# A change to a kernel

A Trainium2 kernel in raw Bass. Each change is traced through the code before it is run; then its result is given, and at the end why.

## The inputs

From the reference program:

~~~python
D_MODEL = 1024
BATCH = 1
SEQ = 256
DEPTH = 1
MEM_LEN = 256
MEM_HEADS = 4
MEM_HEAD_DIM = D_MODEL // MEM_HEADS
A_HEADS = 8
A_HEAD_DIM = 64
A_WIDTH = A_HEADS * A_HEAD_DIM
MOBA_BLOCK = 256
MOBA_TOPK = 3
B_HEADS = 4
B_QK_DIM = 64
B_V_DIM = 2 * B_QK_DIM
B_QK_WIDTH = B_HEADS * 2 * B_QK_DIM
B_WIDTH = B_HEADS * B_V_DIM
MIX_WIDTH = A_WIDTH + B_WIDTH
IN_WIDTH = 3 * A_WIDTH + 2 * B_QK_WIDTH + B_WIDTH
IN_SPLITS = [A_WIDTH, 2 * A_WIDTH, 3 * A_WIDTH, 3 * A_WIDTH + B_QK_WIDTH, 3 * A_WIDTH + 2 * B_QK_WIDTH]
N_ATT_HEADS = A_HEADS + B_HEADS
REL_BUCKETS = 32
REL_MAX_DIST = 128
D_FF = -(-8 * D_MODEL // (3 * 256)) * 256
Q_BLOCK = 128
EPS = 1e-6
NEG_INF = -1e30
DEPTH_2 = 2
HEAD_DIM = 64
ATTN_Q_HEADS = 8
ATTN_KV_HEADS = 2
ATTN_GROUP = ATTN_Q_HEADS // ATTN_KV_HEADS
WINDOW = 128
ATTN_BLOCK = 128
ROPE_THETA = 10000.0
ATTN_WIDTH = ATTN_Q_HEADS * HEAD_DIM
KV_WIDTH = ATTN_KV_HEADS * HEAD_DIM
CONV_WIDTH = D_MODEL // 2
SHORT_CONV_K = 3
GLA_HEADS = 4
def setup_inputs(seed=0):
    out = dict(first_inputs(seed))
    for name, value in second_inputs(seed + 1).items():
        if name != "x":
            out[name + "_2"] = value
    return out
def setup_inputs(seed=0):
    import zlib
    import numpy as np
    out = dict(_drawn_inputs(seed))
    spreads = {}
    factors = {'moba_out_g': 3.037,
     'diff_subln_g': 3.437,
     'cross_norm_g': 8.0,
     'mem_norm_g': 8.0,
     'ffn_norm_g': 3.022,
     'ffn_conv_b_2': 3.083,
     'ple_norm_2': 5.677,
     'hy_q_norm_2': 8.0,
     'hy_k_norm_2': 8.0,
     'gla_gate_bias_2': 2.961,
     'gla_o_norm_2': 3.019,
     'hy_sinks_2': 6.493}
    for name, (base, spread) in spreads.items():
        noise = np.random.default_rng([zlib.crc32(name.encode()), seed]).standard_normal(out[name].shape)
        drawn = base * np.exp(spread * noise) if base else spread * noise
        out[name] = __import__('jax').numpy.asarray(drawn.astype(out[name].dtype))
    for name, factor in factors.items():
        out[name] = (out[name] * factor).astype(out[name].dtype)
    return out
~~~

## The kernel

This version passes the check below. Parts that the changes do not touch are left out, as marked.

~~~python
from contextlib import ExitStack
import math
import numpy as np
import concourse.bass as bass
from concourse import mybir
F32 = mybir.dt.float32
F32R = mybir.dt.float32r
I32 = mybir.dt.int32
U8 = mybir.dt.uint8
ALU = mybir.AluOpType
ACT = mybir.ActivationFunctionType
AX_X = mybir.AxisListType.X
P = 128
T = 256
# ... lines 15 to 19 left out
U = 3
# ... lines 21 to 31 left out
ATT_HEADS = 12
LEVELS = (64, 32, 16, 8, 4, 2, 1)
PAIRS = FT // 2
# ... lines 35 to 42 stand in the diff
PCOL = {}
_n = 0
for _name, _rows in PARAMS:
# ... lines 46 to 52 left out
PHASES = [("w_in", 12, 12), ("w_ck", 4, 4), ("w_out", 4, 4), ("w_cq", 4, 4), ("w_cv", 4, 4), ("w_co", 4, 4),
          ("up0", FT, FT), ("down0", FT // 2, 0), ("hy_in", 9, 9), ("hy_out", 4, 4), ("ffn1", FT + PAIRS, FT),
# ... lines 55 to 57 left out
FIRST, COUNT, FIRST_OUT = {}, {}, {}
# ... lines 59 to 64 left out
DISTANCE = 112
# ... lines 66 to 83 left out
class Counts:
    def __init__(self, engine):
        self.engine, self.taken, self.sent = engine, {}, {}
        self.per_turn = {}
    def next(self, sem, events=1):
        self.taken[sem] = self.taken.get(sem, 0) + events
        return self.taken[sem]
    def one(self, sem):
        self.sent[sem] = self.sent.get(sem, 0) + 1
        return 1
# ... lines 94 to 122 left out
def program(nc, io, out):
    with ExitStack() as stack:
        place = {"at": (nc.sbuf_base + 31) // 32 * 32}
        def at(name, offset, shape, dtype=F32):
            return nc.alloc_sbuf_tensor_at(name, [P] + shape, dtype, offset=offset)
        def sb(name, shape, dtype=F32, size=None):
            offset = place["at"]
            nbytes = int(np.prod(shape)) * (1 if dtype == U8 else 4) if size is None else size
            place["at"] = offset + (nbytes + 31) // 32 * 32
            return at(name, offset, shape, dtype)
# ... lines 133 to 138 left out
        A_AT = place["at"]
        B_AT = A_AT + KT * 2 * T * 4 + ROOM
        place["at"] = B_AT + KT * 2 * T * 4 + ROOM
        def tiles_at(name, offset, tiles):
            first = offset % 32 // 4
            room = at(name, offset // 32 * 32, [tiles * T + 8], F32R)
            return room[:, first:first + tiles * T].rearrange("p (k t) -> p k t", t=T)
        def parts_at(name, offset):
            first = offset % 32 // 4
            room = at(name, offset // 32 * 32, [KT * 2 * T + 8], F32R)
            both = room[:, first:first + KT * 2 * T].rearrange("p (k a t) -> p k a t", a=2, t=T)
# ... lines 150 to 155 left out
        HY = parts_at("hy_both", A_AT + DISTANCE)
        HO = parts_at("ho_both", B_AT + DISTANCE)
        F1 = parts_at("f1_both", A_AT + DISTANCE)
        P1 = parts_at("p1_both", B_AT + DISTANCE)
        GLA = parts_at("gla_both", A_AT + DISTANCE)
# ... lines 161 to 168 stand in the diff
        rstd = sb("rstd", [T])
        rstd_mem = sb("rstd_mem", [T])
        rstd_tok = sb("rstd_tok", [TT])
        rstd_mem_tok = sb("rstd_mem_tok", [TT])
# ... lines 173 to 178 stand in the diff
        cos_t = sb("cos_t", [T])
        sin_t = sb("sin_t", [T])
        sinks = sb("sinks", [8])
        subln_g = sb("subln_g", [1])
        both_g = sb("both_g", [KT])
        neg_lam = sb("neg_lam", [1])
        lam_dot = sb("lam_dot", [2])
        lam_exp = sb("lam_exp", [2])
        row_max = sb("row_max", [2, 8])
        neg_max = sb("neg_max", [2, 8])
# ... lines 189 to 195 stand in the diff
        H = place["at"]
        H_SIZE = 52 * 1024 + 256
        TR = H + H_SIZE
        TR_SIZE = 17 * 1024 + 512
        assert TR + TR_SIZE <= nc.sbuf_usable_end, (TR + TR_SIZE, nc.sbuf_usable_end)
        KB = 1024
# ... lines 202 to 219 left out
        mem_t = at("mem_t", H + 44 * KB, [KT, T])
        q_mem = (at("q_mem_hi", H + 24 * KB, [KT, T], F32R), at("q_mem_lo", H, [KT, T], F32R))
        C = tuple(tiles_at(name, H + MOVED + offset * KB, KT) for name, offset in (("c_hi", 32), ("c_lo", 44)))
# ... lines 223 to 228 stand in the diff
        gate_act = at("gate_act", TR + 6 * KB, [U, T])
        hid = at("hid", TR + 9 * KB, [U, T])
# ... lines 231 to 286 left out
        G = [g_banks[:, i, :] for i in range(U)]
        D = [d_banks[:, i, :] for i in range(4)] + [g_banks[:, U, :]]
        UP = [[g_banks[:, 2 - 2 * u + other, :] for other in range(2)] for u in range(2)]
        STAT = 4
        bias_dram = nc.dram_tensor("bias_dram", (SKEW, ATT_HEADS * N_DIST), F32, kind="Internal").ap()
        def sem(name):
            return stack.enter_context(nc.semaphore(name))
        loaded = [sem(f"loaded{i}") for i in range(U)]
        hi_done, lo_done = sem("hi_done"), sem("lo_done")
        piece_loaded = [sem(f"piece_loaded{i}") for i in range(4)]
        piece_hi, piece_lo, got_table = sem("piece_hi"), sem("piece_lo"), sem("got_table")
        chunk_done, evicted = sem("chunk_done"), sem("evicted")
        full_dve, full_act = sem("full_dve"), sem("full_act")
        att_full, att_drained = sem("att_full"), sem("att_drained")
        drained_dve, drained_act = sem("drained_dve"), sem("drained_act")
        x_ready, x_gated = sem("x_ready"), sem("x_gated")
        x_hi_done, x_split = sem("x_hi_done"), sem("x_split")
        sq_done, sq_total, sq_for_pe, att_squared = sem("sq_done"), sem("sq_total"), sem("sq_for_pe"), sem("att_squared")
        mean_done, rough_done = sem("mean_done"), sem("rough_done")
        max_done, exp_done, probs_done = sem("max_done"), sem("exp_done"), sem("probs_done")
        mixed_ready = sem("mixed_ready")
        bank_hi = sem("bank_hi")
        lam_dots_done, lam_exp_done = sem("lam_dots_done"), sem("lam_exp_done")
        act_done, tap_done, conv_done = sem("act_done"), sem("tap_done"), sem("conv_done")
        hid_done, hid_hi_done, hid_split = sem("hid_done"), sem("hid_hi_done"), sem("hid_split")
        p_hi_done, p_split = sem("p_hi_done"), sem("p_split")
        angles_done, rope_done, qk_gained, qk_rotated, sink_done = (
            sem(s) for s in ("angles_done", "rope_done", "qk_gained", "qk_rotated", "sink_done"))
        bias_row = sem("bias_row")
        scales_ready, heads_squared = sem("scales_ready"), sem("heads_squared")
        level_read = sem("level_read")
        hy_half_lo = sem("hy_half_lo")
        lr_full, lr_hi_done, lr_split, o_squared = sem("lr_full"), sem("lr_hi_done"), sem("lr_split"), sem("o_squared")
        lr_ready, logit_done, soft_done, decay_done, expo_done, level_ready, gla_scores_done, silu_done = (
            sem(s) for s in ("lr_ready", "logit_done", "soft_done", "decay_done", "expo_done", "level_ready",
                             "gla_scores_done", "silu_done"))
# ... lines 323 to 329 stand in the diff
        cleared = sem("cleared")
        act_own, dve_own, pool_own = sem("act_own"), sem("dve_own"), sem("pool_own")
        def pcol(name, i=0):
# ... lines 333 to 336 left out
        def weights_of(part, c, slot, cols=slice(0, CHUNK)):
# ... lines 338 to 357 left out
        def score_bank(b, t):
            return b if t else (STAT, 0)[b]
# ... lines 360 to 364 left out
        ALL_TOKENS, TOKEN_HALVES, GATED = slice(0, T), (slice(0, P), slice(P, T)), 5
        COPIED_LEVELS, copied = (1, 2), {}
        FINEST = 3 * P // 2
        def finest_bank(t, pair):
# ... lines 369 to 374 stand in the diff
            return slice(i * n, (i + 1) * n)
        def piece_count(c, i):
            return i + 1 if c == 0 else PIECES[0] + i
        block = stack.enter_context(nc.Block())
        @block.sync
        def _(sp):
# ... lines 381 to 389 left out
            def stream(first, last):
                count.each(last - first, lambda i, im: load(i + first, (im + first) % U))
# ... lines 392 to 401 left out
            sp.dma_start(const[:], io["const"]).then_inc(got_const, 16)
# ... lines 403 to 423 left out
            sp.wait_ge(evicted, FIRST_OUT["hy_in"] + 2)
# ... lines 425 to 448 left out
        def _(pe):
# ... lines 450 to 455 left out
            def fill(b, last, full, drained):
                if last is not None:
                    last.then_inc(full, 1)
                due[drained] = due.get(drained, 0) + 1
                free_at[b] = (drained, due[drained])
                return free_at[b]
            def mm(out, lhsT, rhs, start=True, stop=True):
                return pe.matmul(out, lhsT, rhs, start=start, stop=stop, skip_group_check=True)
            def turn(out, src, n=P):
                return pe.transpose(out, src, ident[0:n, 0:n])
            def chunk(name, j, jm, moving, fresh=False, between=None, at_k=None, order=range(KT), in_d=None, half=None):
                c, n = j + FIRST[name], j + FIRST_OUT[name]
                slot, bank = (FIRST[name] + jm) % U, G[(FIRST_OUT[name] + jm) % U]
                pieces = PIECES[c] if isinstance(c, int) and c < len(PIECES) else 1
                if half is not None:
                    pe.wait_ge(half, 1)
                elif pieces == 1:
                    pe.wait_ge(lo_done, c + 1)
                if in_d is not None:
                    bank = D[in_d]
                    acquire(in_d)
                    free_at[in_d] = (evicted, n + 1)
                elif reused(n):
                    pe.wait_ge(evicted, n - (U - 1))
                for k in order:
                    if pieces > 1 and k == KT - KT // pieces:
                        pe.wait_ge(lo_done, c + 1)
                    elif pieces > 1 and k % (KT // pieces) == 0:
                        pe.wait_ge(piece_lo, piece_count(c, k // (KT // pieces)))
                    if half is not None and k == KT // 2:
                        pe.wait_ge(lo_done, c + 1)
                    if k == at_k:
                        between()
                    if fresh:
                        pe.wait_ge(x_split, count.next(x_split))
                    for f in range(2):
                        cols = slice(k * 2 * P + f * P, k * 2 * P + (f + 1) * P)
                        to = bank[:, f * T:(f + 1) * T]
                        mm(to, weights_of(w_hi, c, slot, cols), moving[0][:, k, :], k == order[0] and f == 0, False)
                        mm(to, weights_of(w_hi, c, slot, cols), moving[1][:, k, :], False, False)
                        last = mm(to, weights_of(w_lo, c, slot, cols), moving[0][:, k, :], False, k == order[-1])
                last.then_inc(chunk_done, 1)
# ... lines 498 to 532 left out
            def turn_scale(scale, evictions):
                pe.wait_ge(evicted, evictions)
                acquire(STAT)
                for t in range(TT):
                    last = turn(D[STAT][:, t * P:(t + 1) * P], scale[:, t * P:(t + 1) * P])
                fill(STAT, last, full_dve, drained_dve)
            def chunk_k(c, slot, moving, k0, first, final, to_x):
                pe.wait_ge(lo_done, c + 1)
                order = [(h, f) for f in range(KT) for h in range(2)] if final else [(h, f) for h in range(2) for f in range(KT)]
                for h, f in order:
                    if first and h == 0 and f % 2 == 0:
                        acquire(f // 2)
                    to = D[f // 2][:, (f % 2) * T:(f % 2 + 1) * T]
                    cols = slice(h * DM + f * P, h * DM + (f + 1) * P)
                    m_hi, m_lo = (tile_at(m, k0 + h) for m in moving)
                    mm(to, weights_of(w_hi, c, slot, cols), m_hi, first and h == 0 and f % 2 == 0, False)
                    mm(to, weights_of(w_hi, c, slot, cols), m_lo, False, False)
                    last = mm(to, weights_of(w_lo, c, slot, cols), m_hi, False, final and h == 1)
                    if final and h == 1 and f in (1, 3, 5) and to_x:
                        fill(f // 2, last, full_dve, x_ready)
# ... lines 553 to 562 stand in the diff
            def outputs(name, moving):
                def body(j, jm):
                    early = isinstance(j, int)
                    chunk(name, j, jm, moving, fresh=early and j == 0)
                    if early and j == 1:
                        norm_sum()
                count.each(COUNT[name], body)
            pe.wait_ge(still_ready, 1)
            for i in range(STILL_MATMULS):
                mm(D[1][:, 0:T], still[:, 0:P], still[:])
            for j in range(W_IN_Q):
                if j < 4:
                    chunk("w_in", j, j % U, IN, fresh=j == 0)
                else:
                    chunk_tokens("w_in", j, IN, j - 4)
                if j == 0:
                    pe.wait_ge(got_table, 16 * 2)
                    pe.wait_ge(masked_row, count.next(masked_row))
                    by_distance = mm(D[0][0:ATT_HEADS, 0:N_DIST], table[0:N_BUCKETS + 1, :], onehot[0:N_BUCKETS + 1, :])
# ... lines 582 to 587 stand in the diff
            def score_tiles(q, key, q0, t):
                keys, per_bank = (t + 1) * P, 2 if t else 4
                for pair in range(0, 4 if t else 2, 2):
                    for b in (pair, pair + 1):
                        acquire(score_bank(b, t))
                    for i in range(per_bank):
                        for b in (pair, pair + 1):
                            m, bank = maps_of(b, t)[i], score_bank(b, t)
                            half = slice((m % 2) * 64, (m % 2) * 64 + 64)
                            last = mm(D[bank][:, i * keys:(i + 1) * keys], q[half, q0 + m // 2, t * P:(t + 1) * P], key(m)[half, 0:keys])
                            if i == per_bank - 1:
                                fill(bank, last, full_dve, drained_dve)
            def weigh_values(heads, values, place_of, per_bank, probs, probs_t, full=full_act, drained=drained_act):
                turned = {}
                for step in range(heads // 2 + 1):
                    if step < heads // 2:
                        for h in (2 * step, 2 * step + 1):
# ... lines 605 to 608 left out
                            turned[h] = fill(b, last, full_act, drained_act)
                    if step >= 1:
# ... lines 611 to 620 left out
                        if pair[1] % per_bank == per_bank - 1:
                            fill(b, last, full, drained)
            def half_place(h):
                return D[2 + h // 4][(h % 2) * 64:(h % 2) * 64 + 64, (h // 2 % 2) * T:(h // 2 % 2 + 1) * T]
            chunk("w_in", W_IN_Q, W_IN_Q % U, IN)
            pe.wait_ge(evicted, W_IN_Q)
            score_tiles(qkv, lambda m: qkv[:, 4 + m // 2, :], 0, 1)
            chunk("w_in", 7, 7 % U, IN, between=lambda: score_tiles(qkv, lambda m: qkv[:, 4 + m // 2, :], 0, 0), at_k=3)
            for j in (8, 9):
                chunk("w_in", j, j % U, IN)
            pe.wait_ge(probs_done, count.next(probs_done))
            weigh_values(8, lambda t, h: v_tok[:, t, h * 64:(h + 1) * 64], half_place, 4, scores, probs_t)
            pe.wait_ge(evicted, 10)
            score_tiles(qkv, lambda m: qkv[:, 16 + m // 2, :], 12, 1)
# ... lines 635 to 642 stand in the diff
            pe.wait_ge(probs_done, count.next(probs_done, 2))
            def weigh_values_by_token():
                turned = {}
                for step in range(3):
                    if step < 2:
                        for h in (2 * step, 2 * step + 1):
# ... lines 649 to 652 left out
                            turned[h] = fill(b, last, full_act, drained_act)
                    if step >= 1:
                        for h in (2 * step - 2, 2 * step - 1):
# ... lines 656 to 659 left out
                            to, v = slice(h * P, (h + 1) * P), slice(512 + h * P, 512 + (h + 1) * P)
# ... lines 661 to 664 left out
                for b in (2, 3):
                    fill(b, None, None, drained_dve)
# ... lines 667 to 689 left out
            for h in range(4):
# ... lines 691 to 700 left out
                fill(h, last, full_dve, drained_dve)
            turned = {}
            def turn_probs(h):
# ... lines 704 to 709 left out
                turned[h] = fill(h % 2, last, full_act, drained_dve)
# ... lines 711 to 730 left out
            def ffn(moving):
                count.each(FT, gated_chunk)
                def body(j, jm):
                    pe.wait_ge(hid_split, count.next(hid_split, 2))
                    first, final = (isinstance(j, int) and j == end for end in (0, COUNT["down0"] - 1))
                    chunk_k(j + FIRST["down0"], (FIRST["down0"] + jm) % U, (hid_hi, hid_lo), j * 2, first, final, True)
                count.each(COUNT["down0"], body)
            def conv_ffn(layer, moving):
                name = f"ffn{layer}"
                assert (FIRST_OUT[name] - 1) % U == 0
                def up(p, u):
                    place = up_place(p, u)
# ... lines 743 to 764 left out
                def down(d):
                    place = down_place(d)
                    slot = (FIRST[name] + (place if isinstance(d, int) else 2 * LAG + 2)) % U
                    pe.wait_ge(hid_split, count.next(hid_split))
                    first, final = (isinstance(d, int) and d == end for end in (0, PAIRS - 1))
                    chunk_k(place + FIRST[name], slot, (hid_hi, hid_lo), d * 2, first, final, True)
# ... lines 771 to 776 left out
                count.each(PAIRS, body, unroll=1)
                free_at[STAT] = (evicted, FIRST_OUT[name] + 3)
                for d in range(PAIRS - LAG, PAIRS):
# ... lines 780 to 786 stand in the diff
            acquire(0)
            fill(0, mm(D[0][:, 0:T], half_ones, hy_rot[:, 4, :]), full_dve, mean_done)
            pe.wait_ge(hy_eps_done, 1)
            acquire(3)
            hy_v_turned = []
            def query_sums(t):
                tokens = slice(t * P, (t + 1) * P)
                mm(D[3][:, t * 8:(t + 1) * 8], hy_eps[0:1, tokens], ones[0:1, 0:8], t == 0, False)
# ... lines 795 to 797 left out
            def sums_and_values():
                fill(3, query_sums(1), full_dve, mean_done)
                pe.wait_ge(evicted, FIRST_OUT["hy_in"] + 3)
# ... lines 801 to 803 left out
                hy_v_turned.extend(fill(1, last, full_act, drained_act))
# ... lines 805 to 813 left out
                chunk("hy_in", j, j % U, HY, between=lambda: score_tiles(hy_qk, hy_key, 0, 0), at_k=3 if j == 6 else None)
# ... lines 815 to 817 left out
            def first_hy_out():
                c, bank = FIRST["hy_out"], D[0]
# ... lines 820 to 840 left out
            def embedding(layer, moving):
# ... lines 842 to 844 left out
                for b in range(4):
                    fill(b, None, None, drained_dve)
# ... lines 847 to 906 left out
            def gla_level(i):
                pe.wait_ge(level_ready, count.next(level_ready))
                for t in range(TT):
# ... lines 910 to 922 left out
                    for h in range(4):
                        k = gla_w[i % 2][:, h, cols]
                        if i in COPIED_LEVELS:
                            for start in range(0, P, 2 * n):
                                place = D[b][start:start + n, h * n:(h + 1) * n]
# ... lines 928 to 971 left out
        def _(act):
# ... lines 973 to 996 left out
            def squares(i, src, to=SQUARES, gain=None):
# ... lines 998 to 1188 left out
            def queries_and_keys(i):
                act.wait_ge(chunk_done, FIRST["hy_in"] + i + 1)
                bank = G[(FIRST_OUT["hy_in"] + i) % U]
# ... lines 1192 to 1256 left out
            def conv_ffn(layer, ple_moving):
# ... lines 1258 to 1260 left out
                def split_at(p, i):
                    place = up_place(p, i)
# ... lines 1263 to 1367 left out
            def values_out(j):
                act.wait_ge(chunk_done, FIRST["gla_in"] + j + 1)
                for t in range(TT):
                    bank = G[(j - 1 + t + FIRST_OUT["gla_in"]) % U]
# ... lines 1372 to 1433 left out
        def _(dve):
# ... lines 1435 to 1437 left out
            def add(out, a, b):
                return dve.tensor_tensor(out, a, b, ALU.add)
            def sub(out, a, b):
                return dve.tensor_tensor(out, a, b, ALU.subtract)
            def fused(out, a, scalar, b, op0, op1):
                return dve.scalar_tensor_tensor(out, a, scalar, b, op0, op1)
            def split_lo(c, slot):
# ... lines 1445 to 1447 left out
                sub(weights_of(w_lo, c, slot), raw[:, slot, :], weights_of(w_hi, c, slot).bitcast(F32)).then_inc(lo_done, 1)
# ... lines 1449 to 1453 left out
            def lo_parts(moving, first, src, gains=None):
                for f in range(len(src)):
                    dve.wait_ge(x_hi_done, count.next(x_hi_done))
                    hi, lo = moving[0][:, first + f, :].bitcast(F32), moving[1][:, first + f, :]
                    if gains is None:
                        sub(lo, src[f], hi).then_inc(x_split, 1)
                    else:
                        fused(lo, src[f], gains[f], hi, ALU.mult, ALU.subtract).then_inc(x_split, 1)
# ... lines 1462 to 1466 left out
            def mean(bank, features, width=T, m=mean_sq):
                dve.wait_ge(full_dve, count.next(full_dve))
                dve.tensor_scalar(m[:, 0:width], D[bank][:, 0:width], 1.0 / features, EPS, ALU.mult, ALU.add).then_inc(mean_done, count.one(mean_done))
            def refine(to, width=T, m=mean_sq, r=rough, n=newton):
                dve.wait_ge(rough_done, count.next(rough_done))
                m, r, n = m[:, 0:width], r[:, 0:width], n[:, 0:width]
                dve.wait_ge(mean_done, count.sent[mean_done])
                fused(n, m, -0.5, r, ALU.mult, ALU.mult).then_inc(dve_own, count.one(dve_own))
# ... lines 1475 to 1477 left out
                fused(to[:, 0:width], n, 1.5, r, ALU.add, ALU.mult).then_inc(dve_own, count.one(dve_own))
                dve.wait_ge(dve_own, count.sent[dve_own])
            def token_norm(to=rstd, bank=STAT):
                mean(bank, DM)
                refine(to)
            def add_squares(first, last, squares=SQUARES):
                for i in range(first, last):
                    dve.wait_ge(sq_done, count.next(sq_done))
                    if i > 1:
# ... lines 1487 to 1495 stand in the diff
                token_norm()
            def evict(name, j, jm, to, scale=rstd, split=True):
                mul(to, bank_of(name, j, jm), over(scale[:], 2)).then_inc(evicted, count.one(evicted))
                if split:
                    ahead(name, j, jm)
            def negate_max(s, t, cols, maps=8):
                dve.tensor_reduce(row_max[:, t, 0:maps], s[:, :, cols], AX_X, ALU.max).then_inc(dve_own, count.one(dve_own))
                dve.wait_ge(dve_own, count.sent[dve_own])
                dve.tensor_scalar(neg_max[:, t, 0:maps], row_max[:, t, 0:maps], -1.0, None, ALU.mult).then_inc(max_done, 1)
            def normalise(s, t, cols, width):
                return mul(s[:, :, cols], s[:, :, cols], along(row_rec[:, t, :], width))
            def residual(name, moving, gain, g0=0, split_first=True):
                for j in range(COUNT[name]):
                    pair = x[:, 2 * j:2 * j + 2, :]
                    dve.wait_ge(chunk_done, FIRST[name] + j + 1)
                    add(pair, pair, as_tiles(D[j][:])).then_inc(evicted, count.one(evicted))
# ... lines 1512 to 1521 left out
            def piece_to_lo(c, i):
# ... lines 1523 to 1528 left out
                sub(weights_of(w_lo, c, c, cols), raw[:, c, cols], weights_of(w_hi, c, c, cols).bitcast(F32)).then_inc(lo_done if last else piece_lo, 1)
            dve.memset(still[:], 0.0).then_inc(still_ready, 1)
# ... lines 1531 to 1539 left out
            def evict_tokens(name, j, to, scale):
                dve.wait_ge(chunk_done, j + FIRST[name] + 1)
                for t in range(TT):
                    bank = G[(j - 1 + t + FIRST_OUT[name]) % U]
                    dve.tensor_scalar(to[:, t, :], bank[:], scale[:, t:t + 1], None, ALU.mult).then_inc(evicted, count.one(evicted))
            def turned_scale(to):
                dve.wait_ge(full_dve, count.next(full_dve))
                dve.tensor_copy(to[:], D[STAT][:, 0:T:P]).then_inc(drained_dve, count.one(drained_dve))
# ... lines 1548 to 1557 left out
            for j in range(W_IN_Q):
                first_chunk(j)
                if j == 1:
# ... lines 1561 to 1563 left out
                    dve.tensor_reduce(lam_dot[:], lam_mul[:], AX_X, ALU.add).then_inc(lam_dots_done, 1)
                    dve.tensor_scalar(subln_g[:], pcol("diff_subln_g"), 1.0 - LAMBDA_INIT, None, ALU.mult).then_inc(dve_own, count.one(dve_own))
# ... lines 1566 to 1579 left out
            def score_tiles(s, bias, scale=QK_SCALE):
                for t, cols in ((1, TILE1), (0, TILE0)):
                    for b in range(4 if t else 2):
                        maps = maps_of(b, t)
                        dve.wait_ge(full_dve, count.next(full_dve))
                        fused(s[:, maps.start:maps.stop:2, cols], as_tiles(D[score_bank(b, t)][:], (t + 1) * P), scale,
                                        bias(maps, slice(0 if t else P, 2 * P)), ALU.mult, ALU.add).then_inc(drained_dve, count.one(drained_dve))
                    dve.wait_ge(drained_dve, count.sent[drained_dve])
                    yield t, cols
            def pair_lo(name, j, parts):
                dve.wait_ge(bank_hi, count.next(bank_hi))
                hi, lo = (flat(part[:, 2 * j:2 * j + 2, :]) for part in parts)
                sub(lo, G[(FIRST_OUT[name] + j) % U][:], hi.bitcast(F32)).then_inc(evicted, count.one(evicted))
            def values_lo(j):
                for t in range(TT):
                    dve.wait_ge(bank_hi, count.next(bank_hi))
                    hi, lo = (part[:, t, (j - 1) * 2 * P:(j + 1) * 2 * P] for part in mem_v)
                    bank = G[(j - 1 + t + FIRST_OUT["w_cv"]) % U]
                    fused(lo, bank[:], rstd_mem_tok[:, t:t + 1], hi.bitcast(F32), ALU.mult, ALU.subtract).then_inc(evicted, count.one(evicted))
            def probs_lo(h):
                dve.wait_ge(bank_hi, count.next(bank_hi))
                sub(probs_m[1][:, h, :], D[h % 2][:], probs_m[0][:, h, :].bitcast(F32)).then_inc(drained_dve, count.one(drained_dve))
# ... lines 1602 to 1615 left out
            normalise(scores, 0, TILE0, P).then_inc(probs_done, 1)
            evict("w_in", 8, 2, pair_at(qkv, 8))
            evict("w_in", 9, 0, pair_at(qkv, 9))
# ... lines 1619 to 1625 stand in the diff
                    ahead("w_in", 10, 1)
            dve.wait_ge(full_dve, count.next(full_dve))
            dve.tensor_scalar(mean_sq[:, 0:T], D[1][:, 0:T], 1.0 / (4 * P), EPS, ALU.mult, ALU.add).then_inc(dve_own, count.one(dve_own))
            dve.tensor_scalar(mean_sq[:, T:2 * T], D[1][:, T:2 * T], 1.0 / DM, EPS, ALU.mult, ALU.add).then_inc(mean_done, count.one(mean_done))
            for t, cols, width in ((1, TILE1, 2 * P), (0, TILE0, P)):
                reciprocals(t)
                second = row_rec[:, t, 1::2]
                dve.tensor_scalar(second, second, neg_lam[:, 0:1], None, ALU.mult).then_inc(dve_own, count.one(dve_own))
# ... lines 1634 to 1636 left out
                add(scores[:, 0:4, cols], scores[:, 0::2, cols], scores[:, 1::2, cols]).then_inc(probs_done, 1)
# ... lines 1638 to 1643 left out
            for t in range(TT):
                dve.wait_ge(heads_squared, t + 1)
                dve.tensor_reduce(o_square[:, t * 4:(t + 1) * 4], as_tiles(sq[:, t, :], P), AX_X, ALU.add).then_inc(dve_own, count.one(dve_own))
            dve.wait_ge(dve_own, count.sent[dve_own])
            dve.tensor_scalar(o_mean[:, 0:8], o_square[:, 0:8], 1.0 / P, EPS, ALU.mult, ALU.add).then_inc(mean_done, count.one(mean_done))
# ... lines 1649 to 1672 left out
            dve.wait_ge(full_dve, count.next(full_dve))
            dve.tensor_scalar(q_negated[:], D[STAT][:, 0:T:P], -0.0625, None, ALU.mult).then_inc(dve_own, count.one(dve_own))
            dve.tensor_scalar(q_scale[:], D[STAT][:, 0:T:P], 0.0625, None, ALU.mult).then_inc(drained_dve, count.one(drained_dve))
            pair_lo("w_cq", 3, q_mem)
            ahead("w_cq", 3, 0)
            for b in range(4):
                dve.wait_ge(full_dve, count.next(full_dve))
# ... lines 1680 to 1688 left out
            normalise(scores_mem, 0, slice(0, T), T).then_inc(probs_done, 1)
# ... lines 1690 to 1706 left out
            def from_down(chunks, moving, gain, g0=0, split_first=False):
                for b in range(4):
# ... lines 1709 to 1713 left out
                    add(pair, pair, as_tiles(D[b][:])).then_inc(x_ready, count.one(x_ready))
# ... lines 1715 to 1780 left out
            def hy_evict(j, scale=rstd_mem):
                evict("hy_in", j, j % U, hy[:, 2 * j:2 * j + 2, :], scale=scale, split=False)
# ... lines 1783 to 1789 stand in the diff
            dve.wait_ge(dve_own, count.sent[dve_own])
            dve.wait_ge(full_dve, count.next(full_dve))
            fused(hy_eps[:], D[2][:, 0:T], 64.0 * EPS / DM, hy_eps[:], ALU.mult, ALU.add).then_inc(hy_eps_done, 1)
            fused(mean_sq[:, 0:T], D[2][:, 0:T], 1.0 / DM, rstd[:], ALU.mult, ALU.mult).then_inc(dve_own, count.one(dve_own))
# ... lines 1794 to 1796 left out
            dve.tensor_scalar(mean_sq[:, 0:T], mean_sq[:, 0:T], EPS, None, ALU.add).then_inc(mean_done, count.one(mean_done))
# ... lines 1798 to 1800 left out
            ahead("hy_in", 2, 2)
# ... lines 1802 to 1804 left out
            mul(hy[:, 5, :], G[(FIRST_OUT["hy_in"] + 2) % U][:, T:2 * T], rstd_mem[:]).then_inc(evicted, count.one(evicted))
# ... lines 1806 to 1808 left out
            dve.wait_ge(full_dve, count.next(full_dve))
            add(hy_kmean[:], D[0][:, 0:T], hy_eps[:]).then_inc(mean_done, count.one(mean_done))
            ahead("hy_in", 3, 0)
            dve.wait_ge(full_dve, count.next(full_dve))
            dve.tensor_copy(hy_qmean[:], D[3][:, 0:TT * 8]).then_inc(mean_done, count.one(mean_done))
# ... lines 1814 to 1817 left out
            add(hy_qk[:], hy_cos[:], hy_swap[:]).then_inc(dve_own, count.one(dve_own))
            refine(hy_kmean, T, hy_kmean, hy_krough, hy_knewton)
            fused(hy_qk[:, 4, :], hy_qk[:, 4, :], 8.0, hy_kmean[:], ALU.mult, ALU.mult).then_inc(qk_rotated, count.one(qk_rotated))
# ... lines 1821 to 1825 left out
            for t, cols in score_tiles(hy_scores, lambda maps, c: over(window[:, c], len(maps)), 1.0):
# ... lines 1827 to 1832 left out
                dve.tensor_scalar(neg_max[:, t, :], row_max[:, t, :], -1.0, None, ALU.mult).then_inc(dve_own, count.one(dve_own))
                sub(hy_sink[:, t, :], sinks[:], row_max[:, t, :]).then_inc(max_done, 1)
            hy_evict(5, rstd_mem_sq)
            ahead("hy_in", 6, 0)
            for t, cols, width in ((1, TILE1, 2 * P), (0, TILE0, P)):
                dve.wait_ge(sink_done, count.next(sink_done))
                dve.wait_ge(exp_done, count.next(exp_done))
                add(row_sum[:, t, :], row_sum[:, t, :], hy_sink[:, t, :]).then_inc(dve_own, count.one(dve_own))
# ... lines 1841 to 1883 left out
            def conv_ffn(layer, ple_moving):
# ... lines 1885 to 1887 left out
                def split_at(p, i):
                    place = up_place(p, i)
# ... lines 1890 to 1973 left out
                def half_evict(f):
# ... lines 1975 to 1978 left out
                    bank = (G[(FIRST_OUT[gate] + 3) % U], D[STAT])[f]
# ... lines 1980 to 2014 left out
            def gla_evict(j, split=True):
                if j < 2:
                    bank = bank_of("gla_in", j, j % U).rearrange("p f (t c) -> p f t c", c=P)
# ... lines 2018 to 2148 left out
            dve.wait_ge(full_dve, count.next(full_dve))
# ... lines 2150 to 2153 left out
            def gate_head(h):
                if h != 1:
                    dve.wait_ge(silu_done, count.next(silu_done))
                dve.wait_ge(full_dve, count.next(full_dve))
# ... lines 2158 to 2161 left out
            dve.tensor_scalar(o_mean[:, 0:8], o_square[:, 0:8], 1.0 / (2 * P), EPS, ALU.mult, ALU.add).then_inc(mean_done, count.one(mean_done))
            dve.wait_ge(rough_done, count.next(rough_done))
            dve.wait_ge(mean_done, count.sent[mean_done])
            fused(o_newton, o_mean, -0.5, o_rough, ALU.mult, ALU.mult).then_inc(dve_own, count.one(dve_own))
# ... lines 2166 to 2168 left out
            fused(o_rstd, o_newton, 1.5, o_rough, ALU.add, ALU.mult).then_inc(scales_ready, 1)
# ... lines 2170 to 2183 left out
            first_half, second_half = slice(0, CHUNK // 2), slice(CHUNK // 2, CHUNK)
            sub(weights_of(w_lo, c, c % U, first_half), raw[:, c % U, first_half], weights_of(w_hi, c, c % U, first_half).bitcast(F32)).then_inc(dve_own, count.one(dve_own))
# ... lines 2186 to 2192 left out
            sub(weights_of(w_lo, c, c % U, second_half), raw[:, c % U, second_half], weights_of(w_hi, c, c % U, second_half).bitcast(F32)).then_inc(lo_done, 1)
            residual("gla_out", F2, "ffn_norm_2", KT)
            conv_ffn(2, P2)
        @block.gpsimd
        def _(pool):
# ... lines 2198 to 2203 stand in the diff
            pool.memset(gla_s[:], 0.0)
            pool.memset(restart, 1.0).then_inc(pool_own, 1)
            pool.wait_ge(pool_own, 1)
            pool.memset(restart[:, 0::64], 0.0).then_inc(cleared, 1)
def constants():
# ... lines 2209 to 2215 stand in the diff
    exponent = -np.arange(0, 64, 2, dtype=np.float32) / np.float32(64)
    c[:, C_FREQ] = np.power(np.float32(10000.0), exponent)[i % 32] * np.where(i % 64 < 32, -1.0, 1.0)
    dist = N_DIST - P - 1 - np.arange(N_DIST)
# ... lines 2219 to 2226 left out
    return {"const": c, "onehot": onehot, "level_mask": np.concatenate(masks, axis=1).astype(np.float32)}
# ... lines 2228 to 2285 left out
~~~

## The check

Each version is built for the chip and then run in the instruction-level simulator with its race detector on. The run must end, and the outputs must be finite and agree with the reference within bounds. A version can fail by a data race, a semaphore race, a deadlock, NaN or inf, wrong values, a read of memory that it has not written, or a refusal by the build. The simulator fills memory that was never written with NaN and refuses most reads of bytes that still belong to an earlier tile. The race detector takes semaphore waits and drains, with what follows from them, as order. Queue order serves between TensorE's matmuls and transposes, except in the row-tile case below; on another engine it does not order a compute instruction's write after an earlier compute instruction's read, whatever the distance. It also counts as data races, when nothing orders them, two engines on one PSUM bank and 32-partition quadrant, reads included; two matmuls from different row tiles of one tiling mode into one bank and quadrant; and two Pool instructions in which different Q7 cores both read or both write the same 16 partitions, the cores being counted from each operand's start partition. A wait on an engine's compute instruction covers its earlier compute instructions. Most reads of SBUF or PSUM bytes last written under another tensor's name are refused, padding included.

## Change 1, to the kernel above

~~~diff
--- before.py
+++ after.py
@@ -35,8 +35,8 @@
 LAG = 2
 LR_ROWS = 32
 UP_ROWS = LR_ROWS + 1
-C_IDENT, C_ONES, C_HALF, C_WIN, C_FREQ = 0, 128, 256, 384, 640
-N_CONST = 641
+C_IDENT, C_HALF, C_WIN, C_FREQ = 0, 128, 256, 512
+N_CONST = 513
 PARAMS = [("mix_norm_g", 8), ("moba_out_g", 4), ("diff_subln_g", 1), ("cross_norm_g", 8), ("mem_norm_g", 8),
           ("ffn_norm_g", 8), ("final_norm_g", 8), ("mix_norm_2", 16), ("ffn_norm_2", 16), ("ple_norm_2", 16),
           ("gla_o_norm_2", 2), ("gla_gate_bias_2", 4), ("hy_conv_w_2", 12), ("hy_q_norm_2", 1), ("hy_k_norm_2", 1)]
@@ -161,8 +161,11 @@
         GO = parts_at("go_both", B_AT + DISTANCE)
         F2 = parts_at("f2_both", A_AT + DISTANCE)
         P2 = parts_at("p2_both", B_AT + DISTANCE)
+        SQ_AT = place["at"]
         sq = sb("sq", [2, 2 * T])
         sq_sum = sb("sq_sum", [2 * T])
+        sq_r = at("sq_r", SQ_AT, [2 * T], F32R)
+        sq_sum_r = at("sq_sum_r", SQ_AT + 4 * 4 * T, [2 * T], F32R)
         mean_sq = sb("mean_sq", [2 * T])
         rough = sb("rough", [2 * T])
         newton = sb("newton", [2 * T])
@@ -173,6 +176,7 @@
         q_scale = sb("q_scale", [TT])
         q_negated = sb("q_negated", [TT])
         const = sb("const", [N_CONST])
+        ones_r = sb("ones_r", [P], F32R)
         level_mask = sb("level_mask", [len(LEVELS) + 1, P], U8)
         par = sb("par", [N_PCOLS])
         COS_AT = place["at"]
@@ -189,7 +193,7 @@
         row_sum = sb("row_sum", [2, 8])
         row_rec = sb("row_rec", [2, 8])
         ident = const[:, C_IDENT:C_IDENT + P]
-        ones = const[:, C_ONES:C_ONES + P]
+        ones = ones_r[:].bitcast(F32)
         half_ones = const[:, C_HALF:C_HALF + P]
         window = const[:, C_WIN:C_WIN + 2 * P]
         inv_freq = const[:, C_FREQ:C_FREQ + 1]
@@ -223,6 +227,7 @@
         scores_mem = at("scores_mem", H + 32 * KB, [8, T])
         hid_hi = tiles_at("hid_hi", H + MOVED, FT)
         gain_sq = at("gain_sq", H + 26 * KB, [4, 2 * T])
+        gain_sq_r = at("gain_sq_r", H + 26 * KB, [2 * T], F32R)
         hid_lo = tiles_at("hid_lo", H + MOVED + 22 * KB, FT)
         gated_z = at("gated_z", TR, [2, U, T])
         gate_z, up_z = gated_z[:, 0, :, :], gated_z[:, 1, :, :]
@@ -323,7 +328,7 @@
         got_x = [sem(f"got_x{i}") for i in range(KT // 2)]
         got_const, got_par, got_conv, got_mem, got_bias, got_small, got_rope, got_p, got_gla, got_swap, got_kswap = (sem(s) for s in (
             "got_const", "got_par", "got_conv", "got_mem", "got_bias", "got_small", "got_rope", "got_p", "got_gla", "got_swap", "got_kswap"))
-        still_ready = sem("still_ready")
+        still_ready, ones_ready = sem("still_ready"), sem("ones_ready")
         half_done, half_evicted = sem("half_done"), sem("half_evicted")
         hy_eps_done, conv_tapped, x_gained = sem("hy_eps_done"), sem("conv_tapped"), sem("x_gained")
         bias_stored, masked_row, out_stored = sem("bias_stored"), sem("masked_row"), sem("out_stored")
@@ -369,6 +374,7 @@
             return (2 * len(LEVELS) + 2 * t + pair) % 4
         TURN_BANKS = (0, 1, STAT)
         SQUARES = [sq_sum[:], sq[:, 0, :], sq[:, 1, :], newton[:]]
+        SUM_LO, SUM_HI = slice(0, T), slice(T, 2 * T)
         GAIN_SQUARES = [gain_sq[:, i, :] for i in range(KT // 2)]
         def piece(c, i):
             n = CHUNK // PIECES[c]
@@ -553,10 +559,13 @@
                 last.then_inc(chunk_done, 1)
                 if final and to_x:
                     fill(3, None, None, x_ready)
-            def norm_sum(squares=SQUARES, bank=STAT):
+            def sum_of(to, total, first=True):
+                mm(to, ones_r[:], total[:, SUM_HI], first, False)
+                return mm(to, ones_r[:], total[:, SUM_LO], False, True)
+            def norm_sum(total=sq_sum_r, bank=STAT):
                 pe.wait_ge(sq_total, count.next(sq_total))
                 acquire(bank)
-                fill(bank, mm(D[bank][:, 0:T], ones, squares[0][:, 0:T]), full_dve, mean_done)
+                fill(bank, sum_of(D[bank][:, 0:T], total), full_dve, mean_done)
             def gated_chunk(j, jm):
                 fresh, second = (isinstance(j, int) and j == i for i in range(2))
                 chunk("up0", j, jm, X0, fresh, between=norm_sum, at_k=KT // 2 if second else None)
@@ -582,6 +591,7 @@
                     fill(0, by_distance, full_act, drained_act)
                 if j == 1:
                     pe.wait_ge(got_const, 16)
+                    pe.wait_ge(ones_ready, 1)
                     norm_sum()
                 if j == 2:
                     turn_scale(rstd, 1)
@@ -635,8 +645,8 @@
             chunk_tokens("w_in", 10, IN, 0, between=lambda: score_tiles(qkv, lambda m: qkv[:, 16 + m // 2, :], 12, 0), at_k=3)
             pe.wait_ge(sq_total, count.next(sq_total, 2))
             acquire(1)
-            mm(D[1][:, 0:T], ones, sq[:, 0, 0:T])
-            fill(1, mm(D[1][:, T:2 * T], ones, sq_sum[:, 0:T]), full_dve, mean_done)
+            sum_of(D[1][:, 0:T], sq_r)
+            fill(1, sum_of(D[1][:, T:2 * T], sq_sum_r, False), full_dve, mean_done)
             chunk_tokens("w_in", 11, IN, 1)
             chunk("w_ck", 0, 0, MEM, fresh=True)
             pe.wait_ge(evicted, COUNT["w_in"])
@@ -780,7 +790,7 @@
                     down(d)
             ffn(X0)
             for j in range(4):
-                chunk("hy_in", j, j % U, HY, fresh=j == 0, between=lambda: norm_sum(GAIN_SQUARES, 2), at_k=3 if j == 2 else None)
+                chunk("hy_in", j, j % U, HY, fresh=j == 0, between=lambda: norm_sum(gain_sq_r, 2), at_k=3 if j == 2 else None)
                 if j == 1:
                     norm_sum()
             pe.wait_ge(sq_for_pe, count.next(sq_for_pe, 3))
@@ -1487,9 +1497,16 @@
                         dve.wait_ge(dve_own, count.sent[dve_own])
                     if i > 0:
                         add(squares[0], squares[0], squares[i]).then_inc(dve_own, count.one(dve_own))
-            def halve_squares(squares=SQUARES):
+            def halve_squares(squares=SQUARES, total=sq_sum_r):
                 dve.wait_ge(dve_own, count.sent[dve_own])
-                add(squares[0][:, 0:T], squares[0][:, 0:T], squares[0][:, T:2 * T]).then_inc(sq_total, 1)
+                round_sum(squares[0], total)
+            def round_sum(squares, rounded):
+                total, hi, lo = squares[:, 0:T], rounded[:, SUM_HI], rounded[:, SUM_LO]
+                add(total, total, squares[:, T:2 * T]).then_inc(dve_own, count.one(dve_own))
+                dve.wait_ge(dve_own, count.sent[dve_own])
+                dve.tensor_copy(hi, total).then_inc(dve_own, count.one(dve_own))
+                dve.wait_ge(dve_own, count.sent[dve_own])
+                sub(lo, total, hi.bitcast(F32)).then_inc(sq_total, 1)
             def opening(name):
                 ahead(name, 0, 0)
                 ahead(name, 1, 1)
@@ -1619,7 +1636,7 @@
             dve.wait_ge(att_squared, count.next(att_squared, 2))
             add(sq[:, 0, :], sq[:, 0, :], sq[:, 1, :]).then_inc(dve_own, count.one(dve_own))
             dve.wait_ge(dve_own, count.sent[dve_own])
-            add(sq[:, 0, 0:T], sq[:, 0, 0:T], sq[:, 0, T:2 * T]).then_inc(sq_total, 1)
+            round_sum(sq[:, 0, :], sq_r)
             for t, cols in score_tiles(scores, lambda maps, c: bias_tab[:, 8 + maps.start // 2:8 + maps.stop // 2, c]):
                 negate_max(scores, t, cols)
                 if t == 1:
@@ -1783,7 +1800,7 @@
             dve.memset(hy_conv_in[:, :, 0:2], 0.0).then_inc(dve_own, count.one(dve_own))
             ahead("hy_in", 0, 0)
             add_squares(0, KT // 2, GAIN_SQUARES)
-            halve_squares(GAIN_SQUARES)
+            halve_squares(GAIN_SQUARES, gain_sq_r)
             ahead("hy_in", 1, 1)
             token_norm()
             dve.tensor_scalar(hy_eps[:], mean_sq[:, 0:T], 64.0 * EPS * EPS, None, ALU.mult).then_inc(dve_own, count.one(dve_own))
@@ -2198,6 +2215,8 @@
             count = Counts(pool)
             pool.memset(table[N_BUCKETS:N_BUCKETS + 1, :], MASKED).then_inc(masked_row, count.one(masked_row))
             pool.wait_ge(masked_row, count.sent[masked_row])
+            pool.wait_ge(got_const, 16)
+            pool.tensor_scalar(ones_r[:], ident, 0.0, 1.0, ALU.mult, ALU.add).then_inc(ones_ready, 1)
             pool.wait_ge(x_gated, 1)
             pool.memset(gla_lr[LR_ROWS:UP_ROWS, :], 1.0).then_inc(bias_row, 1)
             pool.wait_ge(bias_row, 1)
@@ -2209,7 +2228,6 @@
     c = np.zeros((P, N_CONST), np.float32)
     i = np.arange(P)
     c[i, C_IDENT + i] = 1.0
-    c[:, C_ONES:C_ONES + P] = 1.0
     c[:, C_HALF:C_HALF + P] = (i[:, None] // 64 == i[None, :] // 64)
     dist = P + i[:, None] - np.arange(2 * P)[None, :]
     c[:, C_WIN:C_WIN + 2 * P] = np.where((dist >= 0) & (dist < P), 0.0, MASKED)
~~~

### Trace

1. The hunks in order.
   - Constants: `C_ONES` goes. `C_HALF`, `C_WIN`, `C_FREQ` become 128, 256, 512, and `N_CONST` 513.
   - Aliases: `sq_r`, `sq_sum_r` and `gain_sq_r` in F32R over `sq`, `sq_sum` and `gain_sq`.
   - New tensor `ones_r`; `ones` becomes its F32 view. New semaphore `ones_ready`. New slices `SUM_LO`, `SUM_HI`.
   - PE: `sum_of` issues two F32R matmuls per total. `norm_sum` takes an alias. One new wait on `ones_ready` at j == 1. Bank D[1] now gets four matmuls, and the hy_in sum in bank 2 reads `gain_sq_r`.
   - DVE: `round_sum` replaces the single halving add in both places.
   - Pool: a wait on `got_const` and a `tensor_scalar` writing `ones_r`. The host constant loses its ones block.

2. Constant layout. ident is 0..127, half 128..255, window 256..511 (`2 * P` wide), frequency column 512, total 513. `constants()` fills all of these by name, and no printed line still names `C_ONES`. The layout is whole.

3. Addresses. `SQ_AT = place["at"]` is taken directly before `sb("sq", [2, 2 * T])`, and `sb` uses `place["at"]` unchanged as its offset, so `sq` begins at SQ_AT. `sq` takes 2·512·4 = 4096 bytes, a multiple of 32, so `sq_sum` begins at SQ_AT + 4096. The alias uses `4 * 4 * T` = 4096: equal. `gain_sq_r` has 512 floats at H + 26 KB, the first pair of `gain_sq`. Space: `const` goes from 2564 (padded 2592) to 2052 (padded 2080) bytes, and `ones_r` adds 512. The net is zero, so H and everything after it stay in place.

4. `round_sum` by hand for `halve_squares()`. `total` = sq_sum[0:256], `hi` = sq_sum_r[256:512], `lo` = sq_sum_r[0:256].
   - The add reads both halves of sq_sum and writes the first. `dve.wait_ge(dve_own, count.sent[dve_own])` follows.
   - The copy writes `hi` over the second half, whose last DVE reader is that add, now waited for. Source and destination are disjoint, so a two-port mode does no harm.
   - After another wait, `sub(lo, total, hi.bitcast(F32)).then_inc(sq_total, 1)` writes exactly the bytes of `total`, element on element. `total` was last written as `sq_sum` and `hi` as `sq_sum_r`, each read under its own name.
   
   Both extra increments go through `count.one(dve_own)`, so `count.sent` stays right for later waits. `sq_total` still rises once per sum, on the last instruction.

5. Name question: does anyone afterwards read `sq_sum`, `sq` or `gain_sq` bytes that were last written under an alias? PE reads only the `_r` names in the changed lines. In the next norm `add_squares` starts with i = 0, which does no add. Its first read of squares[0] comes at i = 1, after two `sq_done` counts, and slot 0 is `sq_sum[:]` at full width. Act's body for `squares` is left out; the printed destination list names whole 512-wide rows. For `sq`, the next printed read is `as_tiles(sq[:, t, :], P)` after `heads_squared`, a fresh Act result. No stale-name read appears.

6. Write-after-read: PE now also reads the second half of each sum. Would Act's next square overwrite it early? Any Act write of a whole row already had to follow PE's read of the first half. Both new matmuls precede the `fill` increment, which sits on the later one, and matmuls complete in order as the Trainium skill's TensorE page says. In the attention step DVE waits `full_dve` before forming `mean_sq`. The rough result depends on `mean_done`, and head squares that depend on the weighed values come later still. The waits inside Act are left out, but the requirement has only widened within the same rows.

7. The pair in D[1]. `sum_of(D[1][:, 0:T], sq_r)`: the first matmul has start True, clears the bank's bits and writes columns 0..255; the second adds `lo`. `sum_of(D[1][:, T:2 * T], sq_sum_r, False)`: start False on columns 256..511, whose bits the first start cleared and nobody has set since, so it overwrites; its `lo` matmul then adds. This is the idiom of the skill's PSUM page, with `first_mm` on the first group only and disjoint columns. Had the second group kept start True, the first would already be finished anyway. The `count.next(sq_total, 2)` wait covers one `round_sum` and one `halve_squares`: two increments, as before.

8. Value. hi is the total rounded to F32R and lo the rounded remainder; ones are exact. The sum hi + lo carries the total nearly to fp32. For the F32R operand, the last writers of `hi`, `lo` and `ones_r` all have F32R outputs. `ones` as F32 in `query_sums` pairs with F32 `hy_eps`: dtypes match there.

9. `ones_r`. Pool: `pool.wait_ge(got_const, 16)`, then ident · 0 + 1 = 1.0 in every element, since ident is finite. The operands are SBUF on 128 partitions, legal for GpSimd. PE waits `ones_ready` at j == 1 before `norm_sum()`, its first printed use. Later uses on PE follow in its queue. Deadlock? Pool first needs only its own `masked_row` and a DMA, neither of which waits on PE in the printed lines, so PE's wait is satisfiable.

10. Pool neighbours. The memset of `table` row 32 is served by core 0 counted from its start, while `ones_r` partitions 32..47 belong to core 2. `pool.wait_ge(masked_row, ...)` orders that pair. On the other side stands `memset(gla_lr[LR_ROWS:UP_ROWS, :])`, again core 0 on partition 32, and Pool does not wait on `ones_ready` itself. Only `pool.wait_ge(x_gated, 1)` stands between. Is `x_gated` behind `ones_ready`? Its increment is left out. If it belongs to the residual stream after a mixing or embedding step, it follows norms that PE ran after waiting `ones_ready`, and the order holds by transitivity. If it came from the opening gain on x, the pair would be unordered. `gla_lr` being a buffer of the last layer favours the late reading, but no printed line fixes it.

11. Weighing. Aliases, in-place rounding, start flags, counts and space all close on printed lines. The riskiest new access is `ones_r`: its PE read is closed by `pe.wait_ge(ones_ready, 1)`, and its Pool neighbour hangs on the unseen `x_gated` increment, a possible data race. The second risk is an unseen user of the spare halves. The forecast is that the version passes.

Verdict before the run: it passes the check (chance of passing: 80 in 100).

### Result

The version passed the check. It also gave the right result on a Trainium2 chip.

## Why change 1 passed

A near version read memory that it had not written, or went out of bounds:

~~~text
RuntimeError: Attempt to read data for sbuf tensor const_79 (id: 36) accessed memory that's potentially conflicting with
  - ones_r_80 (line 127, 
~~~

From that version to this one:

~~~diff
--- before.py
+++ after.py
@@ -36,6 +36,6 @@
 LR_ROWS = 32
 UP_ROWS = LR_ROWS + 1
-C_IDENT, C_ONES, C_HALF, C_WIN, C_FREQ = 0, 128, 256, 384, 640
-N_CONST = 641
+C_IDENT, C_HALF, C_WIN, C_FREQ = 0, 128, 256, 512
+N_CONST = 513
 PARAMS = [("mix_norm_g", 8), ("moba_out_g", 4), ("diff_subln_g", 1), ("cross_norm_g", 8), ("mem_norm_g", 8),
           ("ffn_norm_g", 8), ("final_norm_g", 8), ("mix_norm_2", 16), ("ffn_norm_2", 16), ("ple_norm_2", 16),
@@ -176,7 +176,6 @@
         q_scale = sb("q_scale", [TT])
         q_negated = sb("q_negated", [TT])
-        CONST_AT = place["at"]
         const = sb("const", [N_CONST])
-        ones_r = at("ones_r", CONST_AT + C_ONES * 4, [P], F32R)
+        ones_r = sb("ones_r", [P], F32R)
         level_mask = sb("level_mask", [len(LEVELS) + 1, P], U8)
         par = sb("par", [N_PCOLS])
@@ -195,5 +194,5 @@
         row_rec = sb("row_rec", [2, 8])
         ident = const[:, C_IDENT:C_IDENT + P]
-        ones = const[:, C_ONES:C_ONES + P]
+        ones = ones_r[:].bitcast(F32)
         half_ones = const[:, C_HALF:C_HALF + P]
         window = const[:, C_WIN:C_WIN + 2 * P]
@@ -2218,5 +2217,5 @@
             pool.wait_ge(masked_row, count.sent[masked_row])
             pool.wait_ge(got_const, 16)
-            pool.tensor_copy(ones_r[:], ones).then_inc(ones_ready, 1)
+            pool.tensor_scalar(ones_r[:], ident, 0.0, 1.0, ALU.mult, ALU.add).then_inc(ones_ready, 1)
             pool.wait_ge(x_gated, 1)
             pool.memset(gla_lr[LR_ROWS:UP_ROWS, :], 1.0).then_inc(bias_row, 1)
@@ -2230,5 +2229,4 @@
     i = np.arange(P)
     c[i, C_IDENT + i] = 1.0
-    c[:, C_ONES:C_ONES + P] = 1.0
     c[:, C_HALF:C_HALF + P] = (i[:, None] // 64 == i[None, :] // 64)
     dist = P + i[:, None] - np.arange(2 * P)[None, :]
~~~

The easiest break was the ownership of the ones. `sum_of` needs them as F32R, while `query_sums` still takes `ones[0:1, 0:8]` as F32. The deciding rule comes from the check and the message: most reads of SBUF or PSUM bytes last written under another tensor's name are refused.

The near version placed `ones_r = at("ones_r", CONST_AT + C_ONES * 4, [P], F32R)` over columns of `const`. Pool's `pool.tensor_copy(ones_r[:], ones)` then made `ones_r` the last writer of those 512 bytes, while `ones = const[:, C_ONES:C_ONES + P]` still named them as `const`. The message shows exactly that: a read of `const_79` conflicting with `ones_r_80`. It does not name the instruction; likely it is a matmul that takes `ones`, such as the one in `query_sums`.

Here `ones_r = sb("ones_r", [P], F32R)` owns its bytes, and `ones = ones_r[:].bitcast(F32)` reads them under the name that wrote them. Pool's source is `ident`, columns 0 to 127 of `const`, which no alias overlays. `pe.wait_ge(ones_ready, 1)` puts the write before the first printed read.

The trace in hindsight. The forecast was right. Steps 3 and 9 decided it: `ones_r` has its own 512 bytes, net space is zero (2592 = 2080 + 512), and PE waits for the fill. The name rule was tried only on the sums, in steps 4 and 5; for `ones`, step 8 compared only dtypes, and `hy_eps`'s declaration is left out, so that match was partly guessed. Steps 5 and 6 leaned on Act's unprinted body, and step 10 on the unprinted `x_gated` increment. The pass settles these for the simulator: no stale-name read, and no race reported between Pool's `ones_r` write and its `gla_lr` memset. For the chip there is only one right result.

To carry over. When a constant gets a second tensor in another dtype, list every remaining reader of the old name and check that each reads bytes last written under the name it uses; an overlay written through the alias makes most later reads of those bytes under the old name refused, until they are written under the old name again.
